# A change to a kernel

A Trainium2 kernel in Tile. Each change is traced through the code before it is run; then its result is given, and at the end why.

## The inputs

From the reference program:

~~~python
D_MODEL = 1024
BATCH = 1
SEQ = 512
DEPTH = 2
GRID_W = 64
CTX_LEN = 256
BLOCK_Q = 128
ROPE_THETA = 10000.0
EPS = 1e-6
NEG_INF = -1e30
N_BRANCH = 4
BRANCH_W = D_MODEL // N_BRANCH
HEAD_DIM = 64
A_HEADS = BRANCH_W // HEAD_DIM
A_Q_RANK = D_MODEL // 4
A_KV_RANK = D_MODEL // 8
A_NOPE = 64
A_ROPE = 32
A_V = BRANCH_W // A_HEADS
B_HEADS = BRANCH_W // HEAD_DIM
B_KV_HEADS = 2
WINDOW = 128
C_HEADS = BRANCH_W // HEAD_DIM
NA_KH = 8
NA_KW = 16
NA_QROWS = BLOCK_Q // GRID_W
D_HEADS = BRANCH_W // HEAD_DIM
D_KV_HEADS = 2
A_COLS = A_Q_RANK + A_KV_RANK + A_ROPE
B_COLS = (B_HEADS + 2 * B_KV_HEADS) * HEAD_DIM
C_COLS = 3 * C_HEADS * HEAD_DIM
D_COLS = (D_HEADS + 2 * D_KV_HEADS) * HEAD_DIM
IN_COLS = A_COLS + B_COLS + C_COLS + D_COLS
N_GROUPS = 4
EXPERTS_PER_GROUP = 8
N_EXPERTS = N_GROUPS * EXPERTS_PER_GROUP
TOP_K_IN_GROUP = 2
EXPERT_FF = D_MODEL // 4
MOE_BLOCK = 128
kernel_name = 'hybrid_gated_mixers_hier_moe_dit'
_drawn_inputs = setup_inputs
def setup_inputs(seed: int = 0) -> dict:
    key = jax.random.key(seed)
    keys = iter(jax.random.split(key, 40))
    L, D = DEPTH, D_MODEL
    def normal(shape, std=1.0):
        return std * jax.random.normal(next(keys), shape, jnp.float32)
    def dense(shape, fan_in, gain=1.0):
        return normal(shape, gain * fan_in ** -0.5)
    def norm_gain(shape):
        return 1.0 + normal(shape, 0.01)
    return {
        'x': normal((BATCH, SEQ, D)),
        'c': normal((BATCH, D)),
        'ctx': normal((BATCH, CTX_LEN, D)),
        'c_ctx': normal((D,)),
        'w_mod': dense((L, D, 6 * D), D, 0.5),
        'b_mod': normal((L, 6 * D), 0.01),
        'g_norm_mix': norm_gain((L, D)),
        'w_in': dense((L, D, IN_COLS), D),
        'g_q_a': norm_gain((L, A_Q_RANK)),
        'w_q_b': dense((L, A_Q_RANK, A_HEADS * (A_NOPE + A_ROPE)), A_Q_RANK),
        'g_kv_a': norm_gain((L, A_KV_RANK)),
        'w_kv_b': dense((L, A_KV_RANK, A_HEADS * (A_NOPE + A_V)), A_KV_RANK),
        'sink_b': normal((L, B_HEADS), 0.5),
        'rpb_c': normal((L, C_HEADS, 2 * NA_KH - 1, 2 * NA_KW - 1), 0.1),
        'g_q_d': norm_gain((L, HEAD_DIM)),
        'g_k_d': norm_gain((L, HEAD_DIM)),
        'w_gate': dense((L, N_BRANCH, D, D), D),
        'b_gate': normal((L, N_BRANCH, D), 0.01),
        'w_branch': dense((L, N_BRANCH, BRANCH_W, D), BRANCH_W),
        'w_out': dense((L, D, D), D),
        'g_norm_ffn': norm_gain((L, D)),
        'w_group': dense((L, D, N_GROUPS), D),
        'b_group': normal((L, N_GROUPS), 0.01),
        'w_router': dense((L, D, N_EXPERTS), D),
        'b_router': normal((L, N_EXPERTS), 0.01),
        'w_ff1': dense((L, N_EXPERTS, D, EXPERT_FF), D),
        'w_ff3': dense((L, N_EXPERTS, D, EXPERT_FF), D),
        'w_ff2': dense((L, N_EXPERTS, EXPERT_FF, D), EXPERT_FF),
        'g_final': norm_gain((D,)),
    }
def setup_inputs(seed=0):
    import zlib
    import numpy as np
    out = dict(_drawn_inputs(seed))
    spreads = {}
    factors = {'b_mod': 3.255,
     'g_norm_mix': 8.0,
     'g_q_a': 8.0,
     'g_kv_a': 8.0,
     'sink_b': 8.0,
     'rpb_c': 8.0,
     'g_q_d': 8.0,
     'g_k_d': 8.0,
     'b_gate': 8.0,
     'g_norm_ffn': 3.826,
     'b_group': 4.387,
     'b_router': 5.921,
     'g_final': 5.482}
    for name, (base, spread) in spreads.items():
        noise = np.random.default_rng([zlib.crc32(name.encode()), seed]).standard_normal(out[name].shape)
        drawn = base * np.exp(spread * noise) if base else spread * noise
        out[name] = jnp.asarray(drawn.astype(out[name].dtype))
    for name, factor in factors.items():
        out[name] = (out[name] * factor).astype(out[name].dtype)
    return out
~~~

## The kernel

This version passes the check below. Parts that the changes do not touch are left out, as marked.

~~~python
import math
from contextlib import ExitStack, nullcontext
import numpy as np
import concourse.bass as bass
import concourse.tile as tile
from concourse import mybir
F32 = mybir.dt.float32
F32R = mybir.dt.float32r
BF = mybir.dt.bfloat16
I32 = mybir.dt.int32
AF = mybir.ActivationFunctionType
ALU = mybir.AluOpType
# ... lines 13 to 15 left out
D = 1024
# ... lines 17 to 125 left out
        self.gen, self.deps, self.lat, self.slots, self.need = gen, deps, lat, slots, need
        self.on, self.done, self.t, self.ready = False, False, 0.0, 0.0
# ... lines 128 to 150 left out
        it.on = True
# ... lines 152 to 157 left out
        for cls, after in self.used:
# ... lines 159 to 204 left out
class Build:
# ... lines 206 to 208 left out
    def slot(self, dt=F32, name="slot"):
        if self.fl:
            self.fl.free -= 1
        return self.slots.tile([128, SLOT], dt, name=name, tag="slot", bufs=NSLOT)
# ... lines 213 to 227 left out
    def gslot(self, dt=F32, name="gslot"):
        return self.slots.tile([128, SLOT], dt, name=name, tag="gslot", bufs=NGSLOT)
# ... lines 230 to 233 left out
    def split(self, H, L, src, scale=None, eng=None):
        nc = self.nc
        if scale is None:
            nc.scalar.activation(H, src, AF.Copy)
            (eng or nc.vector).tensor_tensor(L, src, H.bitcast(F32), op=ALU.subtract)
        else:
            nc.scalar.activation(H, src, AF.Copy, scale=scale)
            nc.vector.scalar_tensor_tensor(L, src, scale, H.bitcast(F32), op0=ALU.mult, op1=ALU.subtract)
# ... lines 242 to 268 left out
    def rstd(self, ss, n, mul=None, add=None):
        o = self.tiny.tile([128, 8], F32, name="rs", tag="rs", bufs=6)
        if add is None:
            self.nc.vector.tensor_scalar(o[:, :n], ss, 1.0 if mul is None else mul, EPS, op0=ALU.mult, op1=ALU.add)
        else:
            self.nc.vector.tensor_scalar(o[:, :n], ss, add, EPS, op0=ALU.add, op1=ALU.add)
# ... lines 275 to 277 left out
    def run(self):
        tc, nc = self.tc, self.nc
        with ExitStack() as es:
            E = es.enter_context
            self.cst = E(tc.tile_pool(name="cst", bufs=1))
            self.tiny = E(tc.tile_pool(name="tiny", bufs=1))
            self.ps = E(tc.tile_pool(name="ps", bufs=1, space=PSUM))
            self.dram = E(tc.tile_pool(name="dram", bufs=1, space=DRAM))
            self.slots = E(tc.tile_pool(name="slots", bufs=1))
# ... lines 287 to 294 left out
    def setup(self):
# ... lines 296 to 304 left out
        self.oneb = c.tile([128, 128], BF, name="oneb")
        nc.vector.memset(self.oneb, 1.0)
        def rest():
# ... lines 308 to 311 left out
            self.trib = c.tile([128, 128], BF, name="trib")
        self.rest = rest
    def silu_c(self):
        nc = self.nc
        th = self.tiny.tile([128, 8, 2], F32, name="th0")
        nc.scalar.activation(th, self.cc, AF.Tanh, scale=0.5)
# ... lines 318 to 334 left out
    def mod_seg(self, l, q, new, use=None):
        nc = self.nc
        sl = self.gslot(name="mrow")
# ... lines 338 to 359 left out
    def mix_rows(self, l):
        nc = self.nc
        g = self.gslot(name="gmix")
        sh, A = ([self.slot(name="mixrow") for _ in range(2)] for _ in range(2))
        nc.sync.dma_start(g, bcast(self.a["g_mix"][l]))
        for r in range(2):
            nc.sync.dma_start(sh[r], bcast(self.modd[l][r, 0:D]))
            nc.sync.dma_start(A[r], bcast(self.modd[l][r, D:2 * D]))
            nc.vector.scalar_tensor_tensor(A[r], A[r], 1.0, g, op0=ALU.add, op1=ALU.mult)
        return sh, A
    def begin(self):
# ... lines 371 to 382 left out
        for t in range(6):
            junk = self.gslot(name="junk")
            ss = self.tiny.tile([128, 1], F32, name="ss", tag="ss", bufs=6)
            nc.scalar.activation(junk, x[t], AF.Square, scale=1.0 / 32.0, accum_out=ss)
            rs = self.rstd(ss, 1)
            nc.vector.tensor_scalar(x[t], x[t], rs[:, 0:1], None, op0=ALU.mult)
            tp = self.sps()
            for k in range(8):
                self.tr(tp[:, k * 128:(k + 1) * 128], x[t][:, k * 128:(k + 1) * 128])
            dst, n, t0 = (self.xT[0], 2, t * 128) if t < 4 else (self.xT[1], 4, t * 128 - 512)
            tp = tp.rearrange("p (k n) -> p k n", k=8)
            for i, d in enumerate(dst):
                if i % 2:
                    nc.vector.tensor_copy(d[:, :, t0:t0 + 128], tp[:, i * n:(i + 1) * n])
                else:
                    nc.scalar.activation(d[:, :, t0:t0 + 128], tp[:, i * n:(i + 1) * n], AF.Copy)
        parts = []
        for raw in raws:
            parts.append((self.slot(F32R, "wH"), self.slot(F32R, "wL")))
            self.split(*parts[-1], raw)
        self.unit2 = lambda hl, k: parts[k // 4][hl][:, (k % 4) * 256:(k % 4 + 1) * 256]
        self.mixc = [self.cst.tile([128, 8, 2], F32, name="mixc%d" % q) for q in range(2)]
        def columns(q, row):
            ps = self.bank()
            for c in range(2):
                self.tr(ps[:, c * 128:(c + 1) * 128], row[:, c * 128:(c + 1) * 128])
            v = ps[:, :256].rearrange("p (c g z) -> p g c z", c=2, g=4)[:, :, :, 0:2]
            out = self.mixc[q].rearrange("p (g c) r -> p g c r", c=2)
            g = gcol.rearrange("p (g c) -> p g c", c=2)
            for c in range(2):
                if q == 0:
                    nc.vector.tensor_copy(out[:, :, c], v[:, :, c])
                else:
                    nc.vector.scalar_tensor_tensor(out[:, :, c], v[:, :, c], 1.0, g[:, :, c, None].to_broadcast([128, 4, 2]),
                                                   op0=ALU.add, op1=ALU.mult)
        for q in (1, 0):
            for _ in self.mod_seg(0, q, self.slot, lambda row: columns(q, row)):
                pass
    def layer(self, l, x):
        tc, nc = self.tc, self.nc
        self.l, self.wc, self.LT = l, l == 0, LT[l]
        self.nt = 6 if self.wc else 4
        with ExitStack() as es:
            self.sm, self.nt1 = es.enter_context(tc.tile_pool(name=f"sm{l}", bufs=1, reuse_waits="tile")), NT1
            if l == 0:
                with tc.manual_schedule(engines={mybir.EngineType.SP, mybir.EngineType.PE}):
                    self.begin()
                    self.rest()
                self.mix = None, None
            with tc.manual_schedule(engines={mybir.EngineType.PE}):
                self.dense(x, *self.mix)
            if self.stop <= 10 * l + 3:
                return
        with ExitStack() as es:
            self.sm, self.nt1 = es.enter_context(tc.tile_pool(name=f"sn{l}", bufs=1, reuse_waits="tile")), 4
            with tc.manual_schedule(engines={mybir.EngineType.PE}):
                self.out_proj()
# ... lines 440 to 450 stand in the diff
        ss = self.tiny.tile([128, 1], F32, name="ss", tag="ss", bufs=6)
        nc.scalar.activation(out, x, AF.Square, scale=1.0 / 32.0, accum_out=ss)
        rs = self.rstd(ss, 1)
        nc.vector.scalar_tensor_tensor(out, x, rs[:, 0:1], gain, op0=ALU.mult, op1=ALU.mult)
        return rs
    def dense(self, x, sh, A):
        f = self.fl = Flow(NSLOT - 14 if self.l else NSLOT - 10, FILL[self.l])
        if self.l == 0:
            norms = self.norm0()
        else:
            norms = self.norm1(x, sh, A)
            self.filler(norms[:NG])
        f.norms = norms
        self.attention(norms)
        self.merge()
        E = mybir.EngineType
        with self.tc.manual_schedule(engines={E.DVE, E.Activation, E.Pool}):
            f.run(norms)
            if not f.fill.on:
                f.step(f.fill)
        f.run()
        self.fl = None
    def h_tiles(self):
        self.hlat = [[self.slot(F32R, "hT").rearrange("p (k n) -> p k n", k=2) for _ in range(4)] for _ in range(2)]
        self.hctx = [[self.slot(F32R, "hT").rearrange("p (k n) -> p k n", k=4) for _ in range(2)] for _ in range(2)]
    def norm0(self):
        nc, f = self.nc, self.fl
        self.h_tiles()
        sh, A = self.mixc
        def pair(k, r):
            n = (2, 4)[r]
            tiles = []
            for i in (k, k + 1):
                src = self.xT[r][i // n][:, i % n]
                H, L = ((self.hlat, self.hctx)[r][z][i // n][:, i % n] for z in range(2))
                a, b = A[:, i, r:r + 1], sh[:, i, r:r + 1]
                if i == k:
                    nc.vector.tensor_scalar(src, src, a, b, op0=ALU.mult, op1=ALU.add)
                    nc.scalar.activation(H, src, AF.Copy)
                else:
                    nc.scalar.activation(src, src, AF.Identity, scale=a, bias=b)
                    nc.scalar.activation(H, src, AF.Copy)
                tiles.append((L, src, H))
            def low():
                for L, src, H in tiles:
                    nc.vector.tensor_tensor(L, src, H.bitcast(F32), op=ALU.subtract)
                self.give((k + 1) % n == n - 1)
            return low
        def chain(r):
            last = None
            for k in range(0, 8, 2):
                low = pair(k, r)
                if last:
                    last()
                last = low
            last()
        def until(t):
            yield t, ()
        E = mybir.EngineType
        with self.tc.manual_schedule(engines={E.DVE, E.Activation, E.Pool}):
            chain(0)
            self.filler([])
            f.step(f.fill)
            chain(1)
        items = [f.item(until(t)) for t in (9500.0, 15500.0)]
        f.items += items
        f.fill.deps = items[:1]
        return items[:1] * 4 + items[1:] * 2
    def filler(self, deps):
        self.fl.fill = Item(self.gates(), deps, 0.0, 0, ())
    def norm1(self, x, sh, A):
        nc, l, f = self.nc, self.l, self.fl
        self.h_tiles()
        def row(t):
            if t >= 6:
# ... lines 526 to 536 stand in the diff
                for i in range(NAHEAD):
                    row(i)
            yield self.LT["row"] + self.LT["rows"] * t, ("S",)
            tp = self.sps()
            f.use("S", self.LT["norm"])
            for k in range(8):
                self.tr(tp[:, k * 128:(k + 1) * 128], self.h[t][:, k * 128:(k + 1) * 128])
            h, n, t0 = (self.hlat, 2, t * 128) if t < 4 else (self.hctx, 4, t * 128 - 512)
            tp = tp.rearrange("p (k n) -> p k n", k=8)
            part = [(h[0][i][:, :, t0:t0 + 128], h[1][i][:, :, t0:t0 + 128], tp[:, i * n:(i + 1) * n]) for i in range(8 // n)]
            for H, L, src in part:
                nc.scalar.activation(H, src, AF.Copy)
            row(t + NAHEAD)
            for H, L, src in part:
                nc.vector.tensor_tensor(L, src, H.bitcast(F32), op=ALU.subtract)
            self.give(1 + 2 * (t == 3 or t == 5 and l > 0))
            yield self.LT["norm"], ()
        f.items += [f.item(tile(t), need=()) for t in range(6)]
        return list(f.items)
    def hsl(self, hl, k, t0, n):
        if t0 < 512:
            return self.hlat[hl][k // 2][:, k % 2, t0:t0 + n]
        return self.hctx[hl][k // 4][:, k % 4, t0 - 512:t0 - 512 + n]
    def in_unit(self, u):
        eng = self.nc.gpsimd if u in UPOOL else None
        return self.unit(self.a["w_in"][self.l, u - 2].rearrange("p k n -> p (k n)"), 8, None, eng)
    def proj(self, W, t, n=256):
        ps = self.bank()
        self.mm3(ps[:, :n], [(self.hsl(0, k, t * 128, 128), self.hsl(1, k, t * 128, 128), W(0, k), W(1, k))
                               for k in range(8)])
        return ps
    def projT(self, W, c0, t0, n):
        ps = self.bank()
        c = slice(c0, c0 + 128)
        out = ps[:, :n]
        seen = lambda z, k: self.hsl(z, k, t0, n)
        if t0 == 0:
            seen = lambda z, k: self.hsl(z, k, t0, n).rearrange("p (r b c) -> p r b c", r=8, c=8)
            out = out.rearrange("p (b r c) -> p r b c", r=8, c=8)
        self.mm3(out, [(W(0, k)[:, c], W(1, k)[:, c], seen(0, k), seen(1, k)) for k in range(8)])
        return ps
    def nop(self, give=0, fn=None):
        self.give(give)
        if fn:
            fn()
        return
        yield
    def t1(self, name):
        return self.sm.tile([128, 256], F32, name=name, tag="t1", bufs=self.nt1)
    def rope(self, dst, src, C, S, h, rot):
        nc = self.nc
        n = h * rot
        t1, t2 = self.t1("r1"), self.t1("r2")
        v = lambda ap: ap.rearrange("p (h d) -> p h d", h=h)
        w = lambda ap: ap.rearrange("p h (r z c) -> p h r z c", r=2, z=2)
        nc.vector.tensor_tensor(v(t1[:, :n]), src, C, op=ALU.mult)
        for z in range(2):
            nc.vector.tensor_tensor(w(v(t2[:, :n]))[:, :, :, z], w(src)[:, :, :, 1 - z], w(S)[:, :, :, z], op=ALU.mult)
        nc.vector.tensor_tensor(dst, v(t1[:, :n]), v(t2[:, :n]), op=ALU.add)
    def transposed(self, srcs):
        tp = self.bank()
        for i, s in enumerate(srcs):
            self.tr(tp[:, i * 128:(i + 1) * 128], s)
        return tp[:, :len(srcs) * 128].rearrange("p (h n) -> p h n", n=128)
    def hi_lo_rows(self, q, src, scale):
        nc = self.nc
        nc.scalar.activation(q, src, AF.Copy, scale=scale)
        nc.vector.scalar_tensor_tensor(q[64:128], src[64:128], scale, q.bitcast(F32)[64:128],
                                       op0=ALU.mult, op1=ALU.subtract)
    def dup(self):
        return self.sm.tile([128, 3, 2, 64], F32, name="dup", tag="t2", bufs=NT2)
    def doubled(self, src, H):
        d = self.dup()
        self.nc.scalar.activation(d[:, :H], src[:, :, None, :].to_broadcast([128, H, 2, 64]), AF.Copy)
        return d
    def rope_doubled(self, src, C, S, H):
        d = self.dup()
        self.rope(d[:, :H, 0], src, C, S, H, 64)
        self.nc.scalar.activation(d[:, :H, 1], d[:, :H, 0], AF.Copy)
# ... lines 616 to 647 left out
    def grouped(self, u0, br, n, heads, extra=()):
# ... lines 649 to 663 left out
        def proj(hb, t):
# ... lines 665 to 673 left out
            nc.scalar.activation(hf.V[:, t], ps[:, 192:256], AF.Copy)
# ... lines 675 to 707 left out
    def branch_c(self):
        nc, f = self.nc, self.fl
        box, out = {}, []
        def qk(hb, part, t0, n):
# ... lines 712 to 714 left out
            for j in range(2):
                own, oth = slice(64 * j, 64 * j + 64), slice(64 - 64 * j, 128 - 64 * j)
                if part == 0:
                    q = hf.q(t0, n)
                    for d, s, m in ((0, 64, 448), (448, 0, 64)) if t0 == 0 else ((0, 0, n),):
                        d, s = slice(d, d + m), slice(s, s + m)
                        nc.scalar.activation(q[own, j, d], ps[own, s], AF.Copy, scale=-0.125)
# ... lines 722 to 725 left out
                for o in (own, oth):
                    nc.scalar.activation(kh[o, j], ps[own, :n], AF.Copy)
# ... lines 728 to 731 left out
        def val(t):
            ps = self.proj(box["u", 5], t)
            f.use("bk", self.LT["vacc"])
            for i in range(2):
                nc.scalar.activation(box[i].V[:, t], ps[:, 128 * i:128 * i + 128], AF.Copy)
            return
            yield
        def valT(i):
            ps = self.projT(box["u", 5], 128 * i, 0, 512)
            f.use("bk", self.LT["cacc"])
            vT = [self.t1("vT") for _ in range(2)]
            for z in range(2):
                nc.scalar.activation(vT[z], ps[:, 256 * z:256 * z + 256], AF.Copy)
# ... lines 745 to 747 left out
            nc.scalar.activation(box[i].V[:, 0:4], v, AF.Copy)
# ... lines 749 to 769 left out
    def head_norm(self, s, H):
        nc = self.nc
        q = self.t1("sq")[:, :H * 64].rearrange("p (h d) -> p h d", d=64)
        x = self.t1("xnh")[:, :H * 64].rearrange("p (h d) -> p h d", d=64)
        nc.scalar.activation(q, s, AF.Square)
        ss = self.tiny.tile([128, 4], F32, name="ssh", tag="ssh", bufs=4)
        nc.vector.tensor_reduce(ss[:, :H], q, axis=AX.X, op=ALU.add)
        r = self.rstd(ss[:, :H], H, 1.0 / 64.0)
        nc.vector.tensor_tensor(x, s, r[:, :H, None].to_broadcast([128, H, 64]), op=ALU.mult)
        return x
    def branch_d(self):
# ... lines 781 to 795 left out
        def heads(s, t, h0):
# ... lines 797 to 802 left out
            nc.scalar.activation(d[:, :H, 1], d[:, :H, 0], AF.Copy)
# ... lines 804 to 810 left out
    def branch_a(self):
# ... lines 812 to 838 left out
        def lat_norm(ps, n):
            junk = self.t1("sq")
            ss = self.tiny.tile([128, 1], F32, name="ss", tag="ss", bufs=6)
            nc.scalar.activation(junk[:, :n], ps[:, :n], AF.Square, scale=n ** -0.5, accum_out=ss)
            r = self.rstd(ss, 1)
            x = self.t1("xnh")
# ... lines 845 to 850 left out
        def latent(t):
# ... lines 852 to 858 left out
            d = self.t1("kr4")[:, :128].rearrange("p (z c) -> p z c", z=4)
            s = ps[:, 128:160]
            if t < 4:
                self.rope(d[:, 0:1], s[:, None, :], self.rope_a[:, t, 0][:, None], self.rope_a[:, t, 1][:, None], 1, 32)
                nc.scalar.activation(d[:, 1:4], d[:, 0:1].to_broadcast([128, 3, 32]), AF.Copy)
            else:
                nc.scalar.activation(d, s[:, None, :].to_broadcast([128, 4, 32]), AF.Copy)
# ... lines 866 to 874 left out
            nc.scalar.activation(self.KR[:, sl], v[:, 1], AF.Copy)
# ... lines 876 to 881 left out
        def qup(hb, t):
# ... lines 883 to 890 left out
            d4 = self.t1("qr4").rearrange("p (h z c) -> p h z c", h=2, z=4)
            if t < 4:
                b = lambda z: self.rope_a[:, t, z][:, None, :].to_broadcast([128, 2, 32])
                self.rope(d4[:, :, 0], v[:, :, 64:96], b(0), b(1), 2, 32)
                nc.scalar.activation(d4[:, :, 1:4], d4[:, :, 0:1].to_broadcast([128, 2, 3, 32]), AF.Copy)
            else:
                nc.scalar.activation(d4, v[:, :, None, 64:96].to_broadcast([128, 2, 4, 32]), AF.Copy)
# ... lines 898 to 903 left out
        def kup(hb, t):
# ... lines 905 to 912 left out
            nc.scalar.activation(hf.V[:, t].rearrange("p (h d) -> p h d", d=64), v[:, :, 64:128], AF.Copy)
# ... lines 914 to 964 left out
    def values(self, br, n, hb, box, g, see, groups, PT):
# ... lines 966 to 968 left out
        at = [(gi, i, kt) for gi, grp in enumerate(groups) for i, kt in enumerate(grp)]
        at = at[-2:-1] + at[:-2] + at[-1:]
# ... lines 971 to 977 left out
        oT = self.t1("oT")
# ... lines 979 to 992 left out
    def bias_c(self, hb):
        bt = self.slot(name="bt")
        self.nc.gpsimd.dma_start(bt, self.a["rpb"][self.l, hb])
        self.nc.scalar.activation(bt, bt, AF.Copy, scale=-1.0)
        return bt.rearrange("p (j w k) -> p j w k", j=2, w=2)
    def scores(self, br, hb, box, j, g, qi, see, groups, PT):
# ... lines 999 to 1023 left out
        else:
# ... lines 1025 to 1031 left out
            nc.vector.tensor_tensor_reduce(out=S[:, lo:512], in0=S[:, lo:512], in1=bias, op0=ALU.add,
                                           op1=ALU.min, scale=1.0, scalar=m0, accum_out=m)
# ... lines 1034 to 1040 left out
        sm = self.tiny.tile([128, 1], F32, name="sum", tag="sum", bufs=4)
        nc.scalar.activation(Pt[:, :n], S[:, lo:768], AF.Exp, scale=-1.0, bias=m, accum_out=sm)
# ... lines 1043 to 1049 left out
        for gi, grp in enumerate(groups):
# ... lines 1051 to 1059 left out
            nc.scalar.activation(PT[gi][:, i0:i0 + w, qi * 128:(qi + 1) * 128], v, AF.Copy)
        f.left["P"] += 1
    def gates(self):
# ... lines 1063 to 1068 left out
        for i in range(32):
            n, m = ORDER[i // 8], i % 8
            if segs and i % 2 == 1:
                yield from self.mod_seg(*segs.pop(0), self.gslot)
            H, L = self.load_split(self.a["w_gate"][l, n, m].rearrange("p k n -> p (k n)"), self.gslot, eng=GE and nc.gpsimd)
            v = lambda s: s.rearrange("p (k n) -> p k n", k=8)
            H, L = v(H), v(L)
            for t0, tn in [(0, 512), (512, 256)][:1 + self.wc]:
# ... lines 1077 to 1087 left out
                nc.scalar.activation(th[:, :tn], G[:, :tn], AF.Tanh, scale=0.5, bias=hb[:, n, m:m + 1])
# ... lines 1089 to 1091 left out
    def merge(self):
# ... lines 1093 to 1104 left out
        def load(n):
# ... lines 1106 to 1120 left out
            box[n] = o, self.unit(self.a["w_br"][l, n].rearrange("p k n -> p (k n)"), 2, self.gslot)
# ... lines 1122 to 1168 left out
    def out_proj(self):
# ... lines 1170 to 1173 left out
        self.x1 = [None] * self.nt
        for t in order:
            self.x1[t] = self.sm.tile([128, D], F32, name="x1", tag="x1", bufs=self.nt)
            nc.sync.dma_start(self.x1[t], self.xsrc[t])
        g2 = self.gslot(name="g2")
        nc.gpsimd.dma_start(g2, bcast(self.a["g_ffn"][l]))
        gt1, A2, sh2 = [], [], []
        for r in range(ng):
            t = self.row_tile("gt1", 2, r)
            nc.vector.tensor_scalar(t, t, 0.5, None, op0=ALU.mult)
            gt1.append(t)
            sh2.append(self.row_tile("sh2", 3, r))
            t = self.row_tile("sc2", 4, r)
            nc.vector.scalar_tensor_tensor(t, t, 1.0, g2, op0=ALU.add, op1=ALU.mult)
            A2.append(t)
        yl, yc = self.ysplit
        ysl = lambda z, k, t: ((yl[k // 4 * 2 + t // 2] if t < 4 else yc[k // 4])[z]
                               [:, k % 4, t % 2 * 128:t % 2 * 128 + 128])
        wA, cst = self.router(ng)
        self.tk = self.sm.tile([128, 120 + self.nt * 128], F32, name="tk", tag="tk")
        nc.gpsimd.dma_start(self.tk, self.a["toks"][:, :120 + self.nt * 128])
        self.toks = self.tk[:, 120:]
        self.pt = self.sm.tile([128, self.nt, 2], BF, name="pt2", tag="pt2")
        nc.gpsimd.tensor_copy(self.pt, self.tk[:, 120 - 2 * self.nt:120].rearrange("p (t c) -> p t c", c=2))
        self.R = self.sm.tile([128, self.nt, 32], F32, name="R", tag="R")
        self.wp = self.sm.tile([128, self.nt, 3, 32], BF, name="wp", tag="wp")
        self.h2d = self.dram.tile([self.nt * 128, D], F32, name=f"h2d{l}")
        self.M = []
        def quarter(i, t):
            W, x, cs = self.wo[i], self.x1[t], slice(i * 256, (i + 1) * 256)
            ps = self.bank()
            terms = [(ysl(0, k, t), ysl(1, k, t), W(0, k), W(1, k)) for k in range(8)]
            early = i == 0 and t in order[:4]
            if early:
                self.mm3(ps[:, :256], terms[:4], True, False)
                f.use("bk", 9000.0)
                yield 3600.0, ()
                b = f.busy["bk"]
                b[b.index(max(b))] = f.clk
            else:
                self.mm3(ps[:, :256], terms[:4], True, False)
            f.use("bk", self.LT["x"])
            self.mm3(ps[:, :256], terms[4:], False, True)
            tmp = self.t1("xtmp")
            nc.vector.tensor_tensor(tmp, ps[:, :256], gt1[t // 4][:, cs], op=ALU.mult)
            nc.vector.tensor_tensor(x[:, cs], x[:, cs], tmp, op=ALU.add)
        def turn(t):
            hT[t] = self.gslot(name="xT").rearrange("p (k n) -> p k n", k=8)
            h2, ss = part[t] = self.gslot(name="h2"), self.tiny.tile([128, 2], F32, name="ss2", tag="ss2", bufs=2)
            tp = self.sps()
            f.use("S", self.LT["h2T"])
# ... lines 1225 to 1249 stand in the diff
            nc.scalar.activation(hT[t][:, 6:8], tp, AF.Copy)
            yield self.LT["h2"], ("bk",)
            lg = self.bank()
            f.use("bk", self.LT["tps"])
# ... lines 1254 to 1261 stand in the diff
        f.items.append(load)
        for i in range(2):
            f.items += [f.item(quarter(i, t), need=("bk",)) for t in order]
        f.items.append(con)
        q2 = {t: f.item(quarter(2, t), deps=[load], need=("bk",)) for t in order}
        if QM:
            f.items += q2.values()
        t = 0
        for n in RB[l]:
            lt = self.sm.tile([128, n, 36], F32, name="lt", tag="lt")
            posts = []
            for i in range(n):
                u = order[t + i]
                q3 = f.item(quarter(3, u), deps=[load], need=("bk",))
                tr = f.item(turn(u), deps=[q2[u]], lat=self.LT["x1"], need=("S",))
                posts.append(f.item(post(u, lt[:, i]), deps=[tr, q3, con]))
                f.items += ([] if QM else [q2[u]]) + [tr, q3, posts[-1]]
            t += n
            f.items.append(f.item(self.route(t - n, n, lt, t == self.nt), deps=posts))
        f.run()
        self.fl = None
    def w_out(self, half):
        for i in (2 * half, 2 * half + 1):
            self.wo[i] = self.unit(self.a["w_out"][self.l, i].rearrange("p k n -> p (k n)"), 8)
    def triangle(self):
        if self.l == 0:
            tri = self.gslot(name="tri")[:, :128]
            self.nc.gpsimd.dma_start(tri, self.a["tri"])
            self.nc.vector.tensor_copy(self.trib, tri)
    def router(self, ng):
        nc, l = self.nc, self.l
        cols = self.sm.tile([128, 1 + 2 * ng, 8], F32, name="rcol", tag="rcol")
        col = lambda v: v.rearrange("(k p) -> p k", p=128)
        nc.gpsimd.dma_start(cols[:, 0], col(self.a["g_ffn"][l]))
        wr = self.gslot(name="wr")
        w = lambda i: wr[:, 288 * i:288 * i + 288].rearrange("p (k n) -> p k n", k=8)
        nc.gpsimd.dma_start(w(0), self.a["w_r"][l])
        br = self.sm.tile([128, 36], F32, name="brr", tag="brr")
        nc.gpsimd.dma_start(br, bcast(self.a["b_r"][l]))
        ws = self.gslot(name="ws")
        self.ones = ws[:, 576:704]
        nc.gpsimd.memset(self.ones, 1.0)
        wA, cst = [], []
        for r in range(ng):
            sh, sc = cols[:, 1 + 2 * r], cols[:, 2 + 2 * r]
            nc.gpsimd.dma_start(sh, col(self.modd[l][r, 3 * D:4 * D]))
            nc.gpsimd.dma_start(sc, col(self.modd[l][r, 4 * D:5 * D]))
            nc.vector.scalar_tensor_tensor(sc, sc, 1.0, cols[:, 0], op0=ALU.add, op1=ALU.mult)
            bc = lambda v: v[:, :, None].to_broadcast([128, 8, 36])
            nc.gpsimd.tensor_tensor(w(1 + r), w(0), bc(sc), op=ALU.mult)
            s = ws[:, 288 * r:288 * r + 288].rearrange("p (k n) -> p k n", k=8)
            nc.gpsimd.tensor_tensor(s, w(0), bc(sh), op=ALU.mult)
            wA.append(w(1 + r))
            cst.append((s, self.sm.tile([128, 36], F32, name="rcst", tag="rcst", bufs=2), br))
        return wA, cst
    def router_const(self, wA, cst):
        for r, (s, out, br) in enumerate(cst):
            ps = self.bank()
            self.fl.use("bk", self.LT["tps"])
            for k in range(8):
                self.mat(ps[:, :36], self.ones, s[:, k], start=k == 0, stop=k == 7)
            self.nc.vector.tensor_tensor(out, ps[:, :36], br, op=ALU.add)
            cst[r] = out
            if r + 1 < len(cst):
                yield 0.0, ("bk",)
    def route(self, t0, n, lt, last):
        nc, f = self.nc, self.fl
        V = nc.vector
        sm = lambda nm, *sh, dt=F32: self.sm.tile([128] + list(sh), dt, name=nm, tag="r" + nm)
        bc = lambda ap, m: ap[:, :, None].to_broadcast([128, n, m])
        g, e = lt[:, :, 0:4], lt[:, :, 4:36]
        rev, rev4 = (self.tk[:, None, 0:m].to_broadcast([128, n, m]) for m in (32, 4))
        gm, gd, gx, gi = sm("gm", n), sm("gd", n, 4), sm("gx", n, 4), sm("gi", n)
        V.tensor_reduce(gm, g, axis=AX.X, op=ALU.max)
        V.tensor_tensor(gd, g, bc(gm, 4), op=ALU.subtract)
        ge, gw = sm("ge", n, 4), sm("gw", n)
        nc.scalar.activation(ge, gd, AF.Exp)
        V.scalar_tensor_tensor(gx, gd, 0.0, rev4, op0=ALU.is_equal, op1=ALU.mult)
        V.tensor_reduce(gi, gx, axis=AX.X, op=ALU.max)
        V.tensor_tensor(gx, rev4, bc(gi, 4), op=ALU.not_equal)
        I, v = sm("I", 2, n), sm("v", 2, n)
        rt = self.gslot(name="rt")[:, :128 * n].rearrange("p (k n e) -> p k n e", k=4, n=n)
        em, c, oh = rt[:, 0], rt[:, 1], rt[:, 2:4]
        for i in range(n):
            q = lambda ap: ap[:, i].rearrange("p (a b) -> p a b", a=4)
            V.scalar_tensor_tensor(q(em), gx[:, i, :, None].to_broadcast([128, 4, 8]), -BIG, q(e), op0=ALU.mult, op1=ALU.add)
        for k in range(2):
            V.tensor_reduce(v[:, k], em, axis=AX.X, op=ALU.max)
            V.tensor_tensor(c, em, bc(v[:, k], 32), op=ALU.is_equal)
            V.tensor_tensor(c, c, rev, op=ALU.mult)
            V.tensor_reduce(I[:, k], c, axis=AX.X, op=ALU.max)
            V.tensor_tensor(oh[:, k], rev, bc(I[:, k], 32), op=ALU.is_equal)
            if k == 0:
                V.scalar_tensor_tensor(em, oh[:, 0], -BIG, em, op0=ALU.mult, op1=ALU.add)
        M = self.sm.tile([128, n, 32], BF, name="M", tag="M", bufs=2)
        V.tensor_tensor(M, oh[:, 0], oh[:, 1], op=ALU.add)
        self.M += [M[:, i] for i in range(n)]
        ex, den = sm("ex", n), sm("den", n)
        V.tensor_tensor(ex, v[:, 1], v[:, 0], op=ALU.subtract)
        nc.scalar.activation(ex, ex, AF.Exp)
        yield self.LT["route"], ("bk",)
        ps = self.bank()
        f.use("bk", self.LT["tps"])
        pv = ps[:, :32 * n].rearrange("p (n e) -> p n e", n=n)
        for i in range(n):
            for j in range(t0 + i):
                self.mat(pv[:, i], self.oneb, self.M[j], start=j == 0, stop=False)
            self.mat(pv[:, i], self.trib, M[:, i], start=t0 + i == 0, stop=True)
        if t0 == 0:
            self.jobs = self.experts()
        jobs = self.jobs
        if last:
            pc = self.bank()
            f.use("bk", self.LT["tps"])
            for j, m in enumerate(self.M):
                self.mat(pc[:, :32], self.oneb, m, start=j == 0, stop=j == len(self.M) - 1)
        with self.tc.manual_schedule(engines={mybir.EngineType.DVE}) if last else nullcontext():
            V.scalar_tensor_tensor(self.R[:, t0:t0 + n], M, -1000.0, pv, op0=ALU.mult, op1=ALU.add)
            jobs[0].prep(t0, n)
            if last:
                self.xg = [self.sm.tile([128, D], F32, name="xg", tag="rows", bufs=3) for i in range(2)]
                for x in self.xg:
                    nc.gpsimd.memset(x, 0.0)
                self.nx = 0
                yield self.LT["rank"], ("bk",)
                jobs[0].index()
                jobs[0].fetch()
                self.overflow_count(pc[:, :32])
            jobs[1].prep(t0, n)
            if last:
                yield 0.0, ("bk",)
                jobs[1].index()
        V.tensor_reduce(gw, ge, axis=AX.X, op=ALU.add)
        V.reciprocal(gw, gw)
        V.tensor_scalar(den, ex, 1.0, None, op0=ALU.add)
        V.reciprocal(den, den)
        w = sm("w", 2, n)
        V.scalar_tensor_tensor(w[:, 0], den, 0.5, gw, op0=ALU.mult, op1=ALU.mult)
        V.tensor_tensor(w[:, 1], w[:, 0], ex, op=ALU.mult)
        for k in range(2):
            V.tensor_tensor(oh[:, k], oh[:, k], bc(w[:, k], 32), op=ALU.mult)
        W = oh[:, 0]
        V.tensor_tensor(W, W, oh[:, 1], op=ALU.add)
        for i in range(3):
            q = self.wp[:, t0:t0 + n, i]
            nc.scalar.activation(q, W, AF.Copy)
            if i < 2:
# ... lines 1409 to 1443 left out
    def pairs(self, jobs):
# ... lines 1445 to 1466 left out
        for i in range(self.nt):
            x = self.slot(name="x")
            self.add(i, 128, *prev, x)
            self.x1[i] = x
    def gather(self, ix, n):
# ... lines 1472 to 1475 left out
        else:
            xg = self.gslot(name="xge")
# ... lines 1478 to 1482 left out
    def turned(self, xg, nz):
        nc = self.nc
        s = slice(0, 64 * nz)
        xT = self.gslot(name="xT").rearrange("p (k n) -> p k n", k=8)
        def step(q):
            tp = self.bank().rearrange("p (k n) -> p k n", k=4)
            for i in range(4):
                nc.tensor.transpose(tp[:, i, s], xg[s, (4 * q + i) * 128:(4 * q + i + 1) * 128], self.ident[s, s])
            nc.scalar.activation(xT[:, 4 * q:4 * q + 4, s], tp[:, :, s], AF.Copy)
# ... lines 1492 to 1497 left out
    def overflow_count(self, cnt):
        nc = self.nc
        V = nc.vector
        over = self.gslot(name="over")[:, :352].rearrange("p (e n) -> p e n", e=32)
# ... lines 1502 to 1507 left out
    def overflow_list(self):
        nc = self.nc
        V = nc.vector
        sm = lambda shape, nm, dt=F32: self.sm.tile(shape, dt, name=nm, tag=nm)
        io = self.iota[0:32]
        ps = self.bank()
        for j, M in enumerate(self.M):
            nc.tensor.matmul(ps[0:32, 0:64], M, self.oneb[:, 0:64], start=j == 0, stop=j == len(self.M) - 1)
# ... lines 1516 to 1521 left out
        nbb = sm([32, 64], "nbb", BF)
# ... lines 1523 to 1528 left out
        has = self.gslot(name="has")[0:32, 0:264].rearrange("p (a b) -> p a b", a=24)
# ... lines 1530 to 1536 left out
        valb = sm([32, 72], "ovvb", BF)
# ... lines 1538 to 1559 left out
    def products(self, W, xT, nz=2):
# ... lines 1561 to 1564 left out
        def h(k):
# ... lines 1566 to 1571 left out
            if k == 7:
                H = box["h"]
                th = self.t1("eth")
                nc.scalar.activation(th[s], H[s, :256], AF.Tanh, scale=0.5)
                V.scalar_tensor_tensor(th[s], th[s], 1.0, H[s, :256], op0=ALU.add, op1=ALU.mult)
                box["g"] = self.t1("gg")
                V.tensor_tensor(box["g"][s], th[s], H[s, 256:], op=ALU.mult)
        def t():
            gT = box["gT"] = self.t1("gT").rearrange("p (k n) -> p k n", k=2)
            tp = self.bank().rearrange("p (k n) -> p k n", k=4)
            for i in range(2):
                nc.tensor.transpose(tp[:, i, s], box["g"][s, i * 128:(i + 1) * 128], self.ident[s, s])
            nc.scalar.activation(gT[:, :, s], tp[:, 0:2, s], AF.Copy)
# ... lines 1585 to 1594 left out
    def result(self, Y, job, n):
# ... lines 1596 to 1599 left out
        yL, yH = self.gslot(F32R, "yeL"), self.gslot(F32R, "yeH")
        G, y = self.gt2[0], self.gslot(name="ye")
        if self.wc:
            nc.scalar.activation(y[s], G[s], AF.Copy, scale=con[0][s])
            V.scalar_tensor_tensor(y[s], self.gt2[1][s], con[1][s], y[s], op0=ALU.mult, op1=ALU.add)
            G = y
        to = self.gslot(F32R, "to")[:, :self.nt * 128]
# ... lines 1607 to 1612 left out
    def add(self, t, n, to, yH, yL, out=None):
# ... lines 1614 to 1620 left out
        nc.vector.tensor_tensor(self.x1[t] if out is None else out, self.x1[t], ps, op=ALU.add)
    def combine(self):
        nc, l = self.nc, self.l
        if l < NL - 1:
            x2d = self.dram.tile([NTOK, D], F32, name=f"x2d{l}")
            self.xsrc = [x2d[t * 128:(t + 1) * 128] for t in range(6)]
            for t in range(6):
                nc.sync.dma_start(self.xsrc[t], self.x1[t])
            return self.x1
        gf = self.sm.tile([128, D], F32, name="gf", tag="rows", bufs=3)
        nc.gpsimd.dma_start(gf, bcast(self.a["g_fin"][0]))
        for t in range(self.nt):
            o = self.slot(name="o")
            self.normed2(self.x1[t], o, gf)
            nc.sync.dma_start(self.out[0, t * 128:(t + 1) * 128], o)
class Pair:
    def __init__(self, b, p, W, le=None, lr=None, nz=2):
        self.b, self.p, self.W, self.le, self.lr, self.nz = b, p, W, le, lr, nz
    def prep(self, t0=0, n=None):
# ... lines 1640 to 1642 left out
        if t0 == 0:
            self.at = b.sm.tile([128, nt, 2, 64], BF, name="at", tag="at", bufs=2)
        at = self.at
# ... lines 1646 to 1655 left out
        self.wx = b.sm.tile([128, nt, 3, nz], BF, name="wx", tag="wx")
        oh = b.sm.tile([128, 32], F32, name="ohx", tag="ohx")
        pr = b.gslot(name="prx")
# ... lines 1659 to 1723 left out
                if self.nz == 1 and i >= 2:
                    w = W[z, i] = W[z, i - 2]
                else:
                    w = W[z, i] = b.slot(name="e%d" % i)
                nc.gpsimd.indirect_dma_start(out=w, out_offset=None, in_=w13 if i < 4 else w2,
                                             in_offset=bass.IndirectOffsetOnAxis(ap=wi, axis=0))
            return W[z, i]
        if self.nz == 2:
            for i in range(6):
                for z in range(2):
                    load(z, i)
        return load
class Half:
    def __init__(self, b, kind):
        self.b, self.kind = b, kind
    def alloc(self, part):
        b, kind = self.b, self.kind
        s = lambda nm: b.slot(F32R, nm)
        h2 = lambda ap: ap.rearrange("p (h n) -> p h n", h=2)
        h1 = lambda ap: ap.rearrange("p (h n) -> p h n", h=1)
        if "v" in part and not hasattr(self, "V"):
            self.V = b.sm.tile([128, 6, 64 if kind == "g" else 128], F32, name="V", tag="V", bufs=NV)
        if "q" in part:
            sq, self.sc = h2(s("sq")), s("sc")
            self._q = [sq, h2(self.sc[:, 0:512])]
            if kind == "a":
                self.sd = s("sd")
                self._qr = [h2(s("qr")), h2(self.sd[:, 512:1024])]
        if "k" in part:
            sc = self.sc
            if kind == "g":
                sk = s("sk")
                self._k = [[h1(sk[:, 0:512]), h1(sc[:, 512:768])], [h1(sk[:, 512:1024]), h1(sc[:, 768:1024])]]
            else:
                kh, kl = s("kh"), s("kl")
                sd = self.sd if kind == "a" else s("sd")
                self._k = [[h2(kh), h2(sc[:, 512:1024])], [h2(kl), h2(sd[:, 0:512])]]
    def _tok(self, pair, t0, n):
        return pair[0][:, :, t0:t0 + n] if t0 < 512 else pair[1][:, :, t0 - 512:t0 - 512 + n]
    def q(self, t0, n):
        return self._tok(self._q, t0, n)
    def qr(self, t0, n):
        return self._tok(self._qr, t0, n)
    def k(self, hl, t0, n):
        return self._tok(self._k[hl], t0, n)
    def kh(self, hl, j, t0, n):
        return self.k(hl, t0, n)[:, j if self.kind != "g" else 0]
    def v(self, j, t):
# ... lines 1772 to 1783 stand in the diff
NV = 2
NT1 = 8
NT2 = 3
GE = False
UPOOL = (3,)
FILL = (0.8, 0.4)
WINDOW = 80
ORDER = (1, 0, 2, 3)
PEX = 2
PRE = (26, 26)
LT = (dict(row=300.0, rows=3000.0, norm=3000.0, evac=2000.0, bacc=1300.0, bt=2200.0, dacc=5148.0, dt=3600.0, lacc=2000.0, lt=2990.0, uacc=1500.0,
          ut=2200.0, kacc=1350.0, kt=1300.0, cacc=3750.0, vacc=1050.0, tps=1800.0, tps2=1208.0, S=4500.0, Sb=500.0, T=5100.0,
          Tc=800.0, pt=268.0, pv=1000.0, oacc=479.0, gacc=900.0, merge=3000.0, th=8000.0, mod=1500.0,
          load=6000.0, x=1980.0, h2=536.0, h2T=1725.0, x1=1100.0, x2=1200.0, rank=800.0, route=5250.0),
      dict(row=180.0, rows=3000.0, norm=3900.0, evac=2000.0, bacc=1950.0, bt=1320.0, dacc=2860.0, dt=3600.0, lacc=2000.0, lt=3887.0, uacc=1500.0,
          ut=2200.0, kacc=1148.0, kt=1300.0, cacc=3750.0, vacc=1050.0, tps=1800.0, tps2=2588.0, S=5850.0, Sb=500.0, T=5100.0,
          Tc=800.0, pt=383.0, pv=1690.0, oacc=479.0, gacc=900.0, merge=3000.0, th=4800.0, mod=1500.0,
          load=6000.0, x=1980.0, h2=536.0, h2T=1984.0, x1=1100.0, x2=1200.0, rank=800.0, route=9450.0))
def kernel(**inputs):
    import concourse.bacc as _bacc
    import concourse.tile as _tile
    from concourse.bass_utils import run_bass_kernel_spmd as _run
    nc = _bacc.Bacc("TRN2", target_bir_lowering=False, num_devices=1)
    arrays, aps = {}, {}
    for name, v in prep(**{k: np.asarray(v) for k, v in inputs.items()}).items():
        v = np.ascontiguousarray(v)
        arrays[f"in_{name}_dram"] = v
        aps[name] = nc.dram_tensor(f"in_{name}_dram", v.shape, mybir.dt.from_np(v.dtype), kind="ExternalInput").ap()
    out = nc.dram_tensor("out_0_dram", (1, SEQ, D), F32, kind="ExternalOutput").ap()
    with _tile.TileContext(nc) as tc:
        Build(tc, aps, out).run()
    r = _run(nc, [arrays], core_ids=[0])
    return r.results[0]["out_0_dram"]
~~~

## The check

Each version is built for the chip and then run in the instruction-level simulator with its race detector on. The run must end, and the outputs must be finite and agree with the reference within bounds. A version can fail by a data race, a semaphore race, a deadlock, NaN or inf, wrong values, a read of memory that it has not written, or a refusal by the build. The simulator fills memory that was never written with NaN and refuses most reads of bytes that still belong to an earlier tile. Tile gives a tile its slot at its first write; tiles of one tag take their slots in the order in which the code first writes them, while other ready work may be reordered; a deadlock over slots is found when the kernel is built.

## Change 1, to the kernel above

~~~diff
--- before.py
+++ after.py
@@ -440,11 +440,13 @@
             if self.stop == 10 * l + 4:
                 return
             return self.moe()
-    def stat(self, x, t):
+    def stat(self, x, t, A):
         nc = self.nc
         h = self.h[t] = self.slot(name="h")
         ss = self.tiny.tile([128, 1], F32, name="ss", tag="ss", bufs=6)
-        nc.scalar.activation(h, x[t], AF.Square, scale=1.0 / 32.0, accum_out=ss)
+        junk = self.gslot(name="junk")
+        nc.scalar.activation(junk, x[t], AF.Square, scale=1.0 / 32.0, accum_out=ss)
+        nc.vector.tensor_tensor(h, x[t], A[t // 4], op=ALU.mult)
         self.rs[t] = self.rstd(ss, 1)
     def normed2(self, x, out, gain):
         nc = self.nc
@@ -526,11 +528,10 @@
                 return
             for i in range(t, min(t + 2, 6)):
                 if i not in self.rs:
-                    self.stat(x, i)
+                    self.stat(x, i, A)
             h = self.h[t]
-            nc.vector.scalar_tensor_tensor(h, x[t], self.rs[t][:, 0:1], A[t // 4], op0=ALU.mult, op1=ALU.mult)
+            nc.vector.scalar_tensor_tensor(h, h, self.rs[t][:, 0:1], sh[t // 4], op0=ALU.mult, op1=ALU.add)
             self.give(1)
-            (nc.gpsimd if t in POOLN else nc.vector).tensor_tensor(h, h, sh[t // 4], op=ALU.add)
         def tile(t):
             if t == 0:
                 self.h, self.rs = {}, {}
@@ -1225,25 +1226,18 @@
             for k in range(6):
                 self.tr(tp[:, k * 128:(k + 1) * 128], self.x1[t][:, k * 128:(k + 1) * 128])
             nc.scalar.activation(hT[t][:, 0:6], tp[:, :768].rearrange("p (k n) -> p k n", k=6), AF.Copy)
-            nc.scalar.activation(h2[:, :768], self.x1[t][:, :768], AF.Square, scale=1.0 / 32.0, accum_out=ss[:, 0:1])
+            nc.scalar.activation(tp[:, :768], self.x1[t][:, :768], AF.Square, scale=1.0 / 32.0, accum_out=ss[:, 0:1])
             return
             yield
         def norm2(t, h2, rs):
-            x, r = self.x1[t], t // 4
-            if t in H2P:
-                nc.scalar.activation(h2, x, AF.Copy, scale=rs[:, 0:1])
-                nc.gpsimd.tensor_tensor(h2, h2, A2[r], op=ALU.mult)
-            else:
-                nc.vector.scalar_tensor_tensor(h2, x, rs[:, 0:1], A2[r], op0=ALU.mult, op1=ALU.mult)
-            (nc.gpsimd if t in POOLP else nc.vector).tensor_tensor(h2, h2, sh2[r], op=ALU.add)
+            nc.vector.scalar_tensor_tensor(h2, h2, rs[:, 0:1], sh2[t // 4], op0=ALU.mult, op1=ALU.add)
             nc.scalar.dma_start(self.h2d[t * 128:(t + 1) * 128], h2)
         def post(t, lt):
             x, r = self.x1[t], t // 4
             h2, ss = part[t]
-            nc.scalar.activation(h2[:, 768:], x[:, 768:], AF.Square, scale=1.0 / 32.0, accum_out=ss[:, 1:2])
+            nc.scalar.activation(self.t1("xsq"), x[:, 768:], AF.Square, scale=1.0 / 32.0, accum_out=ss[:, 1:2])
             rs = self.rstd(ss[:, 0:1], 1, add=ss[:, 1:2])
-            if not H2L:
-                norm2(t, h2, rs)
+            nc.vector.tensor_tensor(h2, x, A2[r], op=ALU.mult)
             yield self.LT["x2"], ("bk",)
             tp = self.transposed([x[:, k * 128:(k + 1) * 128] for k in (6, 7)])
             f.use("bk", self.LT["tps"])
@@ -1254,8 +1248,7 @@
             for k in range(8):
                 self.mat(lg[:, :36], hT[t][:, k], wA[r][:, k], start=k == 0, stop=k == 7)
             nc.vector.scalar_tensor_tensor(lt, lg[:, :36], rs[:, 0:1], cst[r], op0=ALU.mult, op1=ALU.add)
-            if H2L:
-                norm2(t, h2, rs)
+            norm2(t, h2, rs)
         hT, part = {}, {}
         load = f.item(self.nop(0, lambda: self.w_out(1)))
         con = f.item(self.router_const(wA, cst), lat=self.LT["row"], need=("bk",))
@@ -1772,12 +1765,9 @@
         return self.V[:, t, 0:64] if self.kind == "g" else self.V[:, t, 64 * j:64 * j + 64]
 NSLOT = 30
 QM = False
-H2L = True
-H2P = ()
-RB = ((3, 3), (2, 2))
-POOLP = (0, 1, 2, 3, 4, 5)
+RB = ((3, 2, 1), (3, 1))
 MORDER = ("h h h h c c h h c c h h g a a c t c", "h h h h c c h h h h g a a c t c")
-NAHEAD, POOLN, NG = 2, (1, 2, 3, 4, 5), 6
+NAHEAD, NG = 2, 6
 NGSLOT = 6
 NPT = 6
 NP = 3
~~~

### Trace

Step 1. The hunks, in order.
- `stat` gains `A`. Its Square output moves from `h` to a new `gslot` named "junk", and DVE writes `h = x*A` (tag "slot").
- `row` passes `A`, and the two final ops become one: `h*rs + sh`. The Pool option is gone.
- In `turn`, the Square output moves from `h2[:, :768]` to `tp[:, :768]` in PSUM.
- `norm2` becomes one DVE op on `h2`, followed by the DMA to `h2d`.
- In `post`, the Square output moves to `t1("xsq")`, DVE writes `h2 = x*A2`, and `norm2` is always called after `lt`.
- In the constants, `H2L`, `H2P`, `POOLP` and `POOLN` go. `RB` goes from `((3, 3), (2, 2))` to `((3, 2, 1), (3, 1))`.

Step 2. `stat` and `row`. Does the algebra hold? Before, the result was (x*rs)*A, then + sh. Now it is (x*A)*rs + sh, with `rs` a `[128, 1]` scalar, which is the same up to rounding. For t = 0, `row(0)` calls `stat` for 0 and 1, so `self.h[0]` is fully written by DVE before the in-place op reads it. At t = 3, `A[3 // 4]` is `A[0]`; at t = 5 it is `A[1]`, and `mix_rows` returns two of each. The accumulator `ss` is still written by the ACT Square, and `rstd` reads it. In `normed2`, the separate final norm, nothing moved. These lines are sound.

Step 3. Can the "junk" slot block? Tag "gslot" has `NGSLOT = 6` buffers. The junk tile has one accessor, the Square, so it is released as soon as that ends. `filler(norms[:NG])` gives the gates all six norm items as dependencies, so the gate loads come behind. Another holder nearby is "gmix", whose last readers are the two `A[r]` ops in `mix_rows`. No reader of junk lies behind a later write, so nothing here closes a circle.

Step 4. `nc.scalar.activation(tp[:, :768], self.x1[t][:, :768], AF.Square, ..., accum_out=ss[:, 0:1])`. Is the output legal? The Trainium skill's PSUM page lets ScalarE write PSUM with 4-byte dtypes; `tp` receives fp32 transposes. The copy to `hT[t][:, 0:6]` reads `tp` first, and the Square overwrites it afterwards on the same engine. Tile tracks that WAR, and also the later WAW with the next transposes in that buffer, so the bank is not shared unordered. No one reads the squares, and `ss[:, 0:1]` goes to SBUF. The access is legal and ordered.

Step 5. `post` and `norm2`. `t1("xsq")` is `[128, 256]` and `x[:, 768:]` is 256 wide, so the shapes agree. `h2` is written over all 1024 columns by `tensor_tensor(h2, x, A2[r])` before `norm2` reads it. `part[t]` is set in `turn`, on which `post` depends through `tr`. `x` is complete: `post` also depends on `q3`, and quarter 2 precedes `turn`. `norm2(t, h2, rs)` keeps its signature. The removed names are read nowhere in the printed lines after the change. In slot terms, `h2` now takes its gslot in `post` rather than in `turn`, so a tile holds its second buffer later than before; each of these holds ends with the DMA to `h2d`, or for `hT` with the logits matmuls. That shortens the holds.

Step 6. `RB`. Do the sums fit? Layer 0 has `nt = 6` and 3 + 2 + 1 = 6; layer 1 has `nt = 4` and 3 + 1 = 4. In the loop, t runs 0, 3, 5, 6 in layer 0, and `t == self.nt` holds only at the third route. `order[t + i]` reaches `order[5]`. The indices hold. What depends on the number of groups is now three `route` calls in layer 0 where there were two, so every tag that `route` writes has to be counted.

Step 7. Tags with one buffer. "lt" and the "r…" tags (`rgm`, `rgd`, and so on) are one buffer each. A tag takes the size of its largest tile, and the first group with n = 3 is the largest. Each such tile is used by its own group's `post` and `route` only, so the next group waits for the last reader of the earlier one. Those readers come earlier in the code, if each `route` ends before the next one begins. The gslot "rt" is likewise last read by its own route in the printed lines. On that order those reuses go forward only.

Step 8. The tag "M". The line is `M = self.sm.tile([128, n, 32], BF, name="M", tag="M", bufs=2)`, followed by `V.tensor_tensor(M, oh[:, 0], oh[:, 1], op=ALU.add)` and `self.M += [M[:, i] for i in range(n)]`. By hand, for layer 0:
- route 1 (t0 = 0, n = 3): M tile a takes buffer 0; `self.M` has entries 0 to 2.
- route 2 (t0 = 3, n = 2): M tile b takes buffer 1; entries 3 and 4.
- route 3 (t0 = 5, n = 1): M tile c needs a buffer at its first write, and both are held.

Is tile a dead by then? After the write of c, route 3 runs `for j in range(t0 + i): self.mat(pv[:, i], self.oneb, self.M[j], ...)` with j = 0 to 4. Entries 0 to 2 are tile a, and 3 and 4 are tile b. Then `self.mat(pv[:, i], self.trib, M[:, i], ..., stop=True)` reads c. As `last` is true, `for j, m in enumerate(self.M): self.mat(pc[:, :32], self.oneb, m, ...)` reads a again. `overflow_list` reads all of `self.M` later still.

Step 9. Does this close into a cycle? Tile releases a tile only after all its accessors, so the write of c on DVE waits for the release of a, which waits for the `pc` matmuls on a. Those stand on PE behind `trib` with c: `out_proj` runs under `manual_schedule(engines={...PE})`, so the matmuls keep the order of the code. The `trib` matmul reads c and so waits for c's write. That is a circle: write of c, release of a, `pc` matmul on a, `trib` matmul on c, write of c. Even without PE order, first writes of one tag keep code order, so no other buffer of "M" comes free: tile b is also read by the `pc` loop. The earlier `(3, 3)` had exactly two M tiles, matching `bufs=2`. In layer 1, (3, 1) makes two and fits.

Step 10. Could something else free a buffer, or fail sooner? The pool `sn{l}` has `reuse_waits="tile"`, which still waits on tiles. The tag carries its own `bufs=2` and nothing printed raises it. No printed operand is refused, and none is read unwritten (steps 2 to 5). The left-out part of `prep` takes t0 and n, and cannot be checked here.

Step 11. Weighing. The norm rewrites look right, and the PSUM Square is legal and ordered. The one fault found is certain on every schedule: layer 0 needs three live M tiles in two buffers, and the third write waits on readers that follow it. The builder's slot allocation should find it as a deadlock before any simulation starts.

Verdict before the run: it deadlocks (chance of passing: 4 in 100).

### Result

The version deadlocked.

~~~text
DeadlockException: Deadlock detected!
Tile M_9797 (needed by I-9798, InstTensorTensor from kernel.py::1350) is waiting for a slot of tag 'M' (without tag= or offset=, a tile's tag is its name) of pool 'sn0' (bufs=2); all of that tag's slots are held by M_9486, M_9729.
If the tiles on a line above must be live at the same time, raise bufs= for their tag or give some of them another tag.
  line 1803, in kernel: with _tile.TileContext(nc) as tc:
~~~

## Trying a fix

Steps 8 and 9 found this fault: M_9797 is the third group's M in layer 0, and M_9486 and M_9729 are those of the first two, still awaited by later matmuls. The tag needs one buffer per group, three at most, so bufs=3 supplies it.

~~~diff
--- before.py
+++ after.py
@@ -1347,5 +1347,5 @@
             if k == 0:
                 V.scalar_tensor_tensor(em, oh[:, 0], -BIG, em, op0=ALU.mult, op1=ALU.add)
-        M = self.sm.tile([128, n, 32], BF, name="M", tag="M", bufs=2)
+        M = self.sm.tile([128, n, 32], BF, name="M", tag="M", bufs=3)
         V.tensor_tensor(M, oh[:, 0], oh[:, 1], op=ALU.add)
         self.M += [M[:, i] for i in range(n)]
~~~

With three buffers each of the groups of 3, 2 and 1 keeps its own M until the last reader, so the third write waits on nothing behind it. The tag grows by 3 * 32 bf16 values, 192 bytes per partition, which is a small space risk. The gslot order in turn, post and route, and the left-out lines of prep with a third group, could still hide a second fault behind the first. Chance of passing: 77 in 100.

The patched version passed the check.

The pass confirms that three buffers break the circle, and that no second fault stood behind it in this check; the patched version was not run on a chip. The patch cures the fault and keeps the new groups of 3, 2 and 1. It gives up a little space: layer 1 makes two `M` tiles, so its third buffer stays unused. The count could instead follow `len(RB[self.l])`.

## Why change 1 failed

Tile frees a slot only when every accessor of its tile has finished; the message does not print the resulting circle, which follows from the code. A tag whose tiles are all still read after the last of them is written, by reads that cannot run before that write (here because of the PE order), therefore needs as many buffers as tiles. Before the change `(3, 3)` and `(2, 2)` made two `M` tiles per layer, for which `bufs=2` was enough.

On a chip. The build stops while the instructions are being ordered, so no program exists and nothing reaches a chip.

The trace in hindsight. The verdict was right, and by the real cause. Steps 8 and 9 decided it, and the pass of the patched version bears them out.

Step 9's aside "Even without PE order" is unsupported: that tile b is read by the `pc` loop does not by itself make a circle. The PE order given in the same step is what carries the argument.

Step 7's "Those readers come earlier in the code" rested on the unseen scheduler, since `route` reads `ge` after a `yield`. The patched version, with the same groups and, apart from `M`, the same buffers, shows that these reuses do not deadlock in this check, though not that the readers come earlier in the code, and its pass agrees with what steps 2 to 5 found on the norm rewrites and the PSUM Square.

To carry over. When a change alters how many groups a loop makes, count the tiles of each tag that must be live at once over all its iterations, such as those kept in a list that a later step reads, and compare that count with the tag's `bufs`.
